# A change to a kernel

A Trainium2 kernel in Tile for eight cores. Each change is traced through the code before it is run; then its result is given, and at the end why.

## The inputs

From the reference program:

~~~python
D_MODEL = 1024
BATCH = 1
SEQ = 1024
DEPTH = 2
CTX_LEN = 256
GRID_W = 64
HGRN_HEADS = 8
HGRN_HEAD_DIM = D_MODEL // HGRN_HEADS
CHUNK = 64
CONV_WIDTH = 3
FFN_HIDDEN = ((8 * D_MODEL + 3 * 256 - 1) // (3 * 256)) * 256
N_HGRN_LAYERS = (DEPTH + 1) // 2
N_CONV_LAYERS = DEPTH // 2
N_MOD = 6
EPS = 1e-6
F_FLOOR = 1e-6
kernel_name = "hybrid_hgrn2_shortconv_dit_trunk"
_drawn_inputs = setup_float32
def setup_float32(seed: int = 0) -> dict:
    key = jax.random.key(0)
    ks = jax.random.split(key, 16)
    d = D_MODEL
    def nrm(k, shape, scale):
        return scale * jax.random.normal(k, shape, jnp.float32)
    return {
        "x": nrm(ks[0], (BATCH, SEQ, d), 1.0),
        "c": nrm(ks[1], (BATCH, d), 1.0),
        "ctx": nrm(ks[2], (BATCH, CTX_LEN, d), 1.0),
        "c_ctx": nrm(ks[3], (d,), 1.0),
        "ada_w": nrm(ks[4], (DEPTH, d, N_MOD * d), 0.5 * d ** -0.5),
        "ada_b": nrm(ks[5], (DEPTH, N_MOD * d), 0.01),
        "norm_w": 1.0 + nrm(ks[6], (DEPTH, 4, d), 0.05),
        "hgrn_w_in": nrm(ks[7], (N_HGRN_LAYERS, d, 5 * d), d ** -0.5),
        "hgrn_w_out": nrm(ks[8], (N_HGRN_LAYERS, d, d), d ** -0.5),
        "hgrn_gnorm": 1.0 + nrm(ks[9], (N_HGRN_LAYERS, HGRN_HEAD_DIM), 0.05),
        "hgrn_lb": 1.0 + nrm(ks[10], (N_HGRN_LAYERS, HGRN_HEADS * HGRN_HEAD_DIM), 0.5),
        "conv_w_in": nrm(ks[11], (N_CONV_LAYERS, d, 3 * d), d ** -0.5),
        "conv_w": nrm(ks[12], (N_CONV_LAYERS, CONV_WIDTH, d), CONV_WIDTH ** -0.5),
        "conv_w_out": nrm(ks[13], (N_CONV_LAYERS, d, d), d ** -0.5),
        "ffn_w_in": nrm(ks[14], (DEPTH, d, 2 * FFN_HIDDEN), d ** -0.5),
        "ffn_w_out": nrm(ks[15], (DEPTH, FFN_HIDDEN, d), FFN_HIDDEN ** -0.5),
    }
def setup_float32(seed=0):
    import zlib
    import numpy as np
    out = dict(_drawn_inputs(seed))
    spreads = {}
    factors = {'ctx': 37.297, 'c_ctx': 26.881, 'hgrn_gnorm': 8.731}
    for name, (base, spread) in spreads.items():
        noise = np.random.default_rng([zlib.crc32(name.encode()), seed]).standard_normal(out[name].shape)
        drawn = base * np.exp(spread * noise) if base else spread * noise
        out[name] = __import__('jax').numpy.asarray(drawn.astype(out[name].dtype))
    for name, factor in factors.items():
        out[name] = (out[name] * factor).astype(out[name].dtype)
    return out
def setup_inputs():
    return {k: jnp.asarray(v).astype(jnp.bfloat16) for k, v in setup_float32(0).items()}
~~~

## The kernel

This version passes the check below.

~~~python
import numpy as np
import ml_dtypes
import concourse.bass as bass
import concourse.tile as tile
from concourse import mybir
from concourse.masks import make_identity
from concourse.libnrt import PhysicalAddress, logical_to_physical_core_id, get_dma_mask_from_physical
A = mybir.AluOpType
AF = mybir.ActivationFunctionType
F32 = mybir.dt.float32
BF = mybir.dt.bfloat16
I32 = mybir.dt.int32
U8 = mybir.dt.uint8
ALL = [list(range(8))]
PSUM = bass.MemoryType.PSUM
EPS = 1e-6
def input_shard_spec():
    return {
        "ffn_w_out": (None, "hbm", None),
        "conv_w_out": (None, "hbm", None),
        "conv_w": (None, None, "hbm"),
    }
def kernel(tc, ins, outs):
    nc = tc.nc
    ii, tt = np.arange(128)[:, None] % 32, np.arange(256)[None, :] % 32
    mask_np = np.zeros((128, 5, 256), np.uint8)
    for l in range(5):
        b = 1 << l
        mask_np[:, l, :] = (ii // (2 * b) == tt // (2 * b)) & (ii // b != tt // b)
    dmask_np = (ii == tt).astype(ml_dtypes.bfloat16)
    mask_d = nc.inline_tensor(mask_np, "mask_c")
    dmask_d = nc.inline_tensor(dmask_np, "dmask_c")
    pid_a = nc.scalar.partition_id()
    V, ACT, PE, PL = nc.vector, nc.scalar, nc.tensor, nc.gpsimd
    pc = tc.alloc_tile_pool(name="pc", bufs=1)
    pH = tc.alloc_tile_pool(name="pH", bufs=1, side="right")
    pA = tc.alloc_tile_pool(name="pA", bufs=1, side="right")
    a2a = pc.tile([128, 8, 128], BF, name="a2a")
    G1 = pc.tile([128, 8, 2, 2], F32, name="G1")
    G2 = pc.tile([128, 8, 10], F32, name="G2")
    hcs = [[pc.tile([128, 2, 8, 64], BF, name=f"hc{s}{h}") for h in range(2)] for s in range(3)]
    yrs = [[[pc.tile([128, 4, 64], BF, name=f"yr{s}{h}{k}") for k in range(2)] for h in range(2)] for s in range(3)]
    hx = [pA.tile([128, 8, 2, 160], BF, name=f"hx{k}") for k in range(4)]
    wf = pc.tile([128, 8, 1024], BF, name="wf")
    barG = pc.tile([128, 8, 1], F32, name="barG")
    shared = [a2a[:], G1[:], G2[:], hx[0][:], hx[1][:], hx[2][:], hx[3][:]] + [t[:, 1] for p in hcs for t in p] + [t[:] for p in yrs for q in p for t in q] + [wf[:], barG[:]]
    ident = pc.tile([128, 128], BF, name="ident")
    make_identity(nc, ident[:])
    mask = pH.tile([128, 5, 256], U8, name="mask")
    dmask = pH.tile([128, 256], BF, name="dmask")
    epsb = pc.tile([128, 1], F32, name="epsb")
    V.memset(epsb[:], EPS)
    ones = pc.tile([128, 128], BF, name="ones")
    V.memset(ones[:], 1.0)
    with tc.collective(replica_groups=ALL, shared_outs=shared, sems=14) as cc:
        semi = iter(range(14))
        p2s = cc.sems[0:6]
        p2i = iter(range(99))
        def p2p(*pairs):
            ss = [p2s[next(p2i) % 6] for _ in pairs]
            for arm in tc.SwitchCoreId([mybir.EngineType.Pool], n=128):
                me = arm.pa
                peer = PhysicalAddress(me.node_id, me.rid, me.pnc ^ 1)
                m = get_dma_mask_from_physical(me.phys, peer.phys)
                for (dst, src), s in zip(pairs, ss):
                    cc.remote_dma(dst, src, remote_sem=s, pid=peer.pnc, routing_id=peer.rid, dma_engine_mask=m)
            for (dst, src), s in zip(pairs, ss):
                cc.wait_inc(s, 16, acquire=[dst])
        OUTK = ([slice(0, 512), slice(512, 1024)], [slice(0, 256), slice(256, 640), slice(640, 1024)])
        def to_first(dst, src, hp, src_h):
            fks = OUTK[src_h]
            ss = [cc.sems[next(semi)] for _ in fks]
            for arm in tc.SwitchCoreId([mybir.EngineType.Pool], n=256):
                base = arm.logical - arm.logical % 8
                nd = arm.pa.node_id
                first = logical_to_physical_core_id(base, nd)
                pa = PhysicalAddress.from_phys(first)
                masks = [get_dma_mask_from_physical(logical_to_physical_core_id(base + r, nd), first) for r in range(1, 8)]
                r = arm.logical % 8
                for fk, s in zip(fks, ss):
                    if r == 0:
                        cc.wait_inc(s, sum(bin(m).count("1") for m in masks), acquire=[dst[hp, 1:8, fk]])
                    else:
                        cc.remote_dma(dst[hp, r, fk], src[hp, fk], remote_sem=s, pid=pa.pnc, routing_id=pa.rid,
                                      dma_engine_mask=masks[r - 1])
        def newton(pool, ss, shape, n, tag, out=None):
            m = pool.tile(shape, F32, name=tag + "m", tag=tag + "m")
            V.tensor_scalar(m[:], ss, 1.0 / n, EPS, A.mult, A.add)
            t = pool.tile(shape, F32, name=tag + "t", tag=tag + "t")
            y = pool.tile(shape, F32, name=tag + "y", tag=tag + "y")
            V.tensor_scalar(y[:].bitcast(I32), m[:].bitcast(I32), -0.5, 0x5f3759df, A.mult, A.add)
            for it in range(2):
                V.scalar_tensor_tensor(t[:], y[:], -0.5, y[:], A.mult, A.mult)
                V.tensor_tensor(t[:], t[:], m[:], A.mult)
                V.scalar_tensor_tensor(y[:] if it == 0 or out is None else out, t[:], 1.5, y[:], A.add, A.mult)
            return y
        ps = tc.alloc_tile_pool(name="ps1", bufs=1, space=PSUM)
        def mmt():
            return ps.tile([128, 512], F32, name="mm", tag="mm", bufs=3)
        def sct(n=64):
            return ps.tile([128, 8, n], F32, name="sc", tag="sc", bufs=2)
        def tpt():
            return ps.tile([128, 1024], BF, name="tp", tag="tp", bufs=3)
        DEPTH = 3
        issued = []
        def raw(i):
            return getattr(i, "ins", i)
        hold = []
        ET = mybir.EngineType
        ms = tc.manual_schedule(engines={ET.PE, ET.Activation, ET.DVE, ET.Pool})
        ms.__enter__()
        def dma(out, in_, depth=DEPTH):
            i = nc.sync.dma_start(out, in_)
            i = getattr(i, "ins", i)
            while hold:
                tc.add_manual_dep(i, hold.pop().name, mybir.DependencyInfo(
                    mybir.DependencyClass.Sync, mybir.DependencyReason.DATA), reason="after the gather is ready")
            if len(issued) >= depth:
                tc.add_manual_dep(i, issued[-depth].name, mybir.DependencyInfo(
                    mybir.DependencyClass.Sync, mybir.DependencyReason.DATA), reason="pace")
            issued.append(i)
        pdma = nc.gpsimd.dma_start
        sdma = nc.sync.dma_start
        cr = pA.tile([16, 128], BF, name="cr")
        sdma(cr[0:8, :], ins["c"][0].rearrange("(j p) -> j p", p=128))
        sdma(cr[8:16, :], ins["c_ctx"][:].rearrange("(j p) -> j p", p=128))
        pid = nc.sync.partition_id()
        par = pid % 2
        ada0 = pA.tile([128, 8, 256], BF, name="ada0", tag="adc", bufs=3)
        adaw = [ins["ada_w"][l].rearrange("(j p) f -> p j f", p=128) for l in range(2)]
        sdma(ada0[:], adaw[0][:, :, bass.ds(pid * 256, 256)])
        xown = pH.tile([128, 1024], BF, name="xown")
        cown = pA.tile([32, 1024], BF, name="cown")
        nc.scalar.dma_start(xown[:], ins["x"][0, bass.ds(pid_a * 128, 128), :])
        nc.scalar.dma_start(cown[:], ins["ctx"][0, bass.ds(pid_a * 32, 32), :])
        nwr = pA.tile([64, 128], BF, name="nwr")
        pdma(nwr[:], ins["norm_w"].rearrange("l n (j p) -> (l n j) p", p=128))
        abr = pA.tile([96, 128], BF, name="abr")
        pdma(abr[:], ins["ada_b"].rearrange("l (j p) -> (l j) p", p=128))
        W = [pA.tile([128, 8, 128], BF, name=f"W{t}") for t in range(5)]
        win = ins["hgrn_w_in"][0].rearrange("(j p) f -> p j f", p=128)
        def wload(t):
            dma(W[t][:], win[:, :, bass.ds(t * 1024 + pid * 128, 128)])
        wload(2)
        cvr = pA.tile([13, 128], BF, name="cvr")
        pdma(cvr[0:12, :], ins["conv_w"][0].rearrange("w (j p) -> (w j) p", p=128))
        pdma(cvr[12:13, :], ins["hgrn_gnorm"][:, :])
        pdma(mask[:], mask_d[:, :, :])
        pdma(dmask[:], dmask_d[:, :])
        def fin_load(l, j0, pool, tag, n=4, depth=DEPTH):
            t = pool.tile([128, n, 2, 1408], BF, name=f"fi{l}{j0}", tag=tag)
            w = ins["ffn_w_in"][l].rearrange("(j p) f -> p j f", p=128)
            for j in range(n):
                for g in range(2):
                    dma(t[:, j, g, :], w[:, j0 + j, bass.ds(par * 1408 + g * 2816, 1408)], depth)
            return [t[:, j] for j in range(n)]
        def ffn_out_load(l, pool, tag, ks=range(0, 11, 2), t=None):
            if t is None:
                t = pool.tile([128, 11, 1024], BF, name=f"fo{l}", tag=tag)
            w = ins["ffn_w_out"][l].rearrange("(j p) f -> p j f", p=128)
            for k in ks:
                dma(t[:, k:min(11, k + 2), :], w[:, k:min(11, k + 2), :])
            return t
        tp = tpt()
        PE.transpose(tp[:, 0:16], cr[:, :], ident[0:16, 0:16])
        csig = pA.tile([128, 16], F32, name="csig")
        ACT.activation(csig[:], tp[:, 0:16], AF.Sigmoid)
        scT = pA.tile([128, 2, 8], BF, name="scT")
        V.tensor_tensor(scT[:].rearrange("p a b -> p (a b)"), tp[:, 0:16], csig[:], A.mult)
        ssx = pA.tile([128, 2], F32, name="ssx")
        V.memset(ssx[:], 1.0)
        xn = pA.tile([128, 1024], BF, name="xn")
        cn = pA.tile([32, 1024], BF, name="cn")
        rx = pA.tile([128, 128], BF, name="rx")
        rc = pA.tile([32, 32], BF, name="rc")
        ACT.activation(xn[:], xown[:], AF.Square, accum_out=ssx[:, 0:1])
        V.scalar_tensor_tensor(cn[:], cown[:], 1.0, cown[:], A.mult, A.mult, accum_out=ssx[0:32, 1:2])
        mp = mmt()
        for blk in range(2):
            for j in range(8):
                PE.matmul(mp[:, blk * 2:blk * 2 + 2], ada0[:, j, blk * 128:(blk + 1) * 128], scT[:, :, j],
                          start=(j == 0), stop=(j == 7))
        m1 = pA.tile([128, 2, 2], F32, name="m1")
        hold.append(raw(ACT.activation(m1[:].rearrange("p a b -> p (a b)"), mp[:, 0:4], AF.Copy)))
        wload(0)
        s = cc.sems[next(semi)]
        inc = cc.remote_dma_broadcast_einops(G1[:], m1[:], remote_sem=s, repeat="R p a b -> S p R a b")
        cc.wait_inc(s, inc, acquire=[G1[:]])
        r = newton(pA, ssx[:], [128, 2], 1024.0, "nx")
        V.tensor_scalar(rx[:], ident[:], r[:, 0:1], None, A.mult)
        V.tensor_scalar(rc[:], ident[0:32, 0:32], r[0:32, 1:2], None, A.mult)
        tp = tpt()
        PE.transpose(tp[:, 0:64], nwr[:, :], ident[0:64, 0:64])
        PE.transpose(tp[:, 64:160], abr[:, :], ident[0:96, 0:96])
        PE.transpose(tp[:, 160:173], cvr[:, :], ident[0:13, 0:13])
        txs = [mmt(), mmt()]
        tcs = [tpt()[:].bitcast(F32) for _ in range(2)]
        for k in range(2):
            for j in range(4 * k, 4 * k + 4):
                PE.matmul(txs[k][:, (j % 4) * 128:(j % 4) * 128 + 128], xown[:, j * 128:(j + 1) * 128], rx[:], start=True, stop=True)
            for j in range(4 * k, 4 * k + 4):
                PE.matmul(tcs[k][:, (j % 4) * 32:(j % 4) * 32 + 32], cown[:, j * 128:(j + 1) * 128], rc[:], start=True, stop=True)
        wt = sct()[:].rearrange("p a b -> p (a b)")
        for _ in range(7):
            PE.matmul(wt, ident[:], xown[:, 0:512], start=True, stop=True)
        cst = pc.tile([128, 173], F32, name="cst")
        ACT.activation(cst[:], tp[:, 0:173], AF.Copy)
        cst2 = cst[:, 160:173]
        nw = cst[:, 0:64].rearrange("p (l n j) -> p l n j", l=2, n=4)
        ab = cst[:, 64:160]
        mod1 = pH.tile([128, 2, 16], F32, name="mod1")
        aS = pH.tile([128, 2, 8], F32, name="aS")
        for c in range(2):
            V.tensor_tensor(mod1[:, c, :], G1[:].rearrange("p r a b -> p (r a) b")[:, :, c], ab[:, 0:16], A.add)
        for c in range(2):
            V.scalar_tensor_tensor(aS[:, c, :], mod1[:, c, 8:16], 1.0, nw[:, 0, 0, :], A.add, A.mult)
        ho = [pA.tile([128, 2, 160], BF, name=f"ho{k}") for k in range(4)]
        for k in range(4):
            for j2 in range(2):
                j = 2 * k + j2
                last = V.tensor_scalar(ho[k][:, j2, 32:160], txs[k // 2][:, (j % 4) * 128:(j % 4 + 1) * 128], aS[:, 0, j:j + 1],
                                       mod1[:, 0, j:j + 1], A.mult, A.add)
                ACT.activation(ho[k][:, j2, 0:32], tcs[k // 2][:, (j % 4) * 32:(j % 4 + 1) * 32], AF.Identity,
                               bias=mod1[:, 1, j:j + 1], scale=aS[:, 1, j:j + 1])
            s = cc.sems[next(semi)]
            inc = cc.remote_dma_broadcast_einops(hx[k][:], ho[k][:], remote_sem=s, repeat="R p a b -> S p R a b")
            cc.wait_inc(s, inc, acquire=[hx[k][:]])
        hold.append(getattr(last, "ins", last))
        dg = [[None] * 4 for _ in range(3)]
        for w_ in range(3):
            for i in range(4):
                t = pc.tile([128, 128], BF, name=f"dg{w_}{i}")
                V.tensor_scalar(t[:], ident[:], cst2[:, w_ * 4 + i:w_ * 4 + i + 1], None, A.mult)
                dg[w_][i] = t
        us = []
        for k in range(2):
            u = pc.tile([128, 2, 66], BF, name=f"u{k}")
            PL.memset(u[:], 0.0)
            us.append(u)
        wload(3)
        wload(1)
        adc = []
        def adc_load(q):
            t = pA.tile([128, 8, 256], BF, name=f"adc{q}", tag="adc", bufs=3)
            if q < 2:
                dma(t[:], adaw[0][:, :, bass.ds(pid * 512 + 2048 + 256 * q, 256)])
            else:
                dma(t[:], adaw[1][:, :, bass.ds(pid * 768 + 256 * (q - 2), 256)])
            adc.append(t)
        adc_load(0)
        adc_load(1)
        wload(4)
        adc_load(2)
        wout = wf
        wo_d = ins["hgrn_w_out"][0].rearrange("(j p) f -> p j f", p=128)
        f0in = fin_load(0, 0, pc, "fA0")
        F = [pH.tile([128, 1280], F32, name=f"F{d}") for d in range(2)]
        K = [pH.tile([128, 1280], BF, name=f"K{d}") for d in range(2)]
        Q = [pH.tile([128, 1024], BF, name=f"Q{d}") for d in range(2)]
        q0 = pH.tile([128, 1024], BF, name="q0")
        vt = pH.tile([128, 10, 128], BF, name="vt")
        gs = pH.tile([128, 8, 128], BF, name="gs")
        hcx = pA.tile([128, 8, 256], BF, name="hcx")
        for k in range(4):
            PL.tensor_copy(hcx[:, 2 * k:2 * k + 2, :].rearrange("p j (r t) -> p j r t", r=8),
                           hx[k][:, :, :, 0:32].rearrange("p r j t -> p j r t"))
        def tok(j, n):
            return hcx[:, j, :] if n == 0 else hx[j // 2][:, 4 * n - 4:4 * n, j % 2, 32:160]
        def tchunk(j, i):
            return hcx[:, j, i * 128:(i + 1) * 128] if i < 2 else hx[j // 2][:, i - 2, j % 2, 32:160]
        def proj_mm(p, t, n, j0, j1):
            for j in range(j0, j1):
                PE.matmul(p[:, 0:256] if n == 0 else p[:], W[t][:, j, :], tok(j, n), start=(j == 0), stop=(j == 7))
        cols = [(0, 256), (256, 768), (768, 1280)]
        def gate_evac(p, d, n):
            lo, hi = cols[n]
            ACT.activation(F[d][:, lo:hi], p[:, 0:hi - lo], AF.Sigmoid)
            ACT.activation(K[d][:, lo:hi], p[:, 0:hi - lo], AF.Sigmoid, scale=-1.0)
            if n == 0:
                V.tensor_scalar(F[d][:, lo:hi], F[d][:, lo:hi], 1e-6, None, A.max)
        def qmul(d, n):
            f = F[d][:, 256 + 512 * n:768 + 512 * n]
            V.scalar_tensor_tensor(Q[d][:, 512 * n:512 * n + 512], f, 1e-6, q0[:, 512 * n:512 * n + 512], A.max, A.mult)
            V.tensor_scalar(f, f, 1e-6, None, A.max)
        P = pH.tile([128, 8, 128], BF, name="P")
        Pc = pH.tile([128, 256], BF, name="Pc")
        Pd = pH.tile([128, 256], BF, name="Pd")
        T = [F[d][:, 256:] for d in range(2)]
        RC = [pH.tile([128, 256], F32, name=f"RC{d}") for d in range(2)]
        one1 = pH.tile([128, 1], F32, name="one1")
        V.memset(one1[:], 1.0)
        KTc = [pH.tile([128, 2, 128], BF, name=f"KTc{d}") for d in range(2)]
        KTx = [F[d][:, 256:768].bitcast(BF).rearrange("p (a b) -> p a b", a=8) for d in range(2)]
        S0 = [pH.tile([128, 128], BF, name=f"S0{d}") for d in range(2)]
        def blocks(lhs, rhs, view=None):
            t = sct(32)
            for c in range(8):
                for q in range(4):
                    o = c * 128 + q * 32
                    ov, rv = t[q * 32:(q + 1) * 32, c, :], rhs[:, o:o + 32]
                    if view is not None:
                        ov, rv = view(ov), view(rv)
                    PE.matmul(ov, lhs[:, 256 + o:256 + o + 32], rv, start=True, stop=True)
            return t[:].rearrange("p a b -> p (a b)")
        def diag(d):
            t = blocks(K[d], q0)
            if d == 0:
                ACT.activation(Pc[:], t, AF.Copy)
            else:
                V.tensor_tensor(Pd[:], t, dmask[:], A.mult)
        def level(d, l):
            b = 1 << l
            def vw(a, k=1 - d):
                return a.rearrange("p (n two b) -> p n two b", two=2, b=b)[:, :, k, :]
            if l < 5:
                t = blocks(K[d], Q[d], vw)
            elif l == 5:
                t = sct(32)
                for c in range(8):
                    for q in (d, d + 2):
                        o = c * 128 + q * 32
                        o2 = c * 128 + (q ^ 1) * 32
                        PE.matmul(t[q * 32:(q + 1) * 32, c, :], K[d][:, 256 + o:256 + o + 32], Q[d][:, o2:o2 + 32],
                                  start=True, stop=True)
            else:
                t = sct(64)
                for c in range(8):
                    o, o2 = c * 128 + d * 64, c * 128 + (1 - d) * 64
                    PE.matmul(t[d * 64:(d + 1) * 64, c, :], K[d][:, 256 + o:256 + o + 64], Q[d][:, o2:o2 + 64],
                              start=True, stop=True)
            n = 1024 // (2 * b)
            tv = T[d].rearrange("p (n two) -> p n two", two=2)
            qv, kv = vw(Q[d][:]), vw(K[d][:, 256:], d)
            if l < 6:
                V.tensor_tensor(qv, qv, tv[:, :, d:d + 1].to_broadcast([128, n, b]), A.mult)
            PL.tensor_tensor(kv, kv, tv[:, :, 1 - d:2 - d].to_broadcast([128, n, b]), A.mult)
            tn = pH.tile([128, n], F32, name=f"T{l}{d}", tag=f"T{l % 2}{d}")
            V.tensor_tensor(tn[:], tv[:, :, 0], tv[:, :, 1], A.mult)
            T[d] = tn[:]
            if l < 5:
                V.copy_predicated(vw(Pc[:]), vw(mask[:, l, :]), vw(t))
            elif l == 5:
                for q in (d, d + 2):
                    ACT.activation(P[q * 32:(q + 1) * 32, :, (q ^ 1) * 32:(q ^ 1) * 32 + 32],
                                   t[q * 32:(q + 1) * 32, :, :], AF.Copy)
            else:
                ACT.activation(P[d * 64:(d + 1) * 64, :, (1 - d) * 64:(1 - d) * 64 + 64], t[d * 64:(d + 1) * 64, :, :], AF.Copy)
                qlast[d] = (qv, tv)
        qlast = [None, None]
        def q_last(d):
            qv, tv = qlast[d]
            PL.tensor_tensor(qv, qv, tv[:, :, d:d + 1].to_broadcast([128, 8, 64]), A.mult)
        def ctx_scan(d):
            if d == 0:
                V.tensor_tensor_scan(RC[0][:, ::-1], F[0][:, 255::-1], one1[:].to_broadcast([128, 256]), 1.0, A.mult, A.mult)
                PL.tensor_tensor(K[0][:, 0:255], K[0][:, 0:255], RC[0][:, 1:256], A.mult)
            else:
                V.tensor_tensor_scan(RC[1][:], F[1][:, 0:256], one1[:].to_broadcast([128, 256]), 1.0, A.mult, A.mult)
                PL.tensor_tensor(K[1][:, 1:256], K[1][:, 1:256], RC[1][:, 0:255], A.mult)
        def ctx_turn(d):
            tp = tpt()
            for i in range(2):
                PE.transpose(tp[:, i * 128:(i + 1) * 128], K[d][:, i * 128:(i + 1) * 128], ident[:])
            ACT.activation(KTc[d][:].rearrange("p a b -> p (a b)"), tp[:, 0:256], AF.Copy)
        def ctx_state(d):
            p = mmt()
            for i in range(2):
                PE.matmul(p[:, 0:128], KTc[d][:, i, :], vt[:, i, :], start=(i == 0), stop=(i == 1))
            ACT.activation(S0[d][:], p[:, 0:128], AF.Copy)
        m2 = pH.tile([128, 10], F32, name="m2")
        xres = pc.tile([128, 8, 128], F32, name="xres")
        def fill_v(i0):
            n = min(4, 10 - i0)
            p = mmt()
            for i in range(n):
                for j in range(8):
                    PE.matmul(p[:, i * 128:(i + 1) * 128], tchunk(j, i0 + i), W[1][:, j, :],
                              start=(j == 0), stop=(j == 7))
                if i == n - 1:
                    ACT.activation(vt[:, i0:i0 + n, :].rearrange("p a b -> p (a b)"), p[:, 0:n * 128], AF.Copy)
                yield
        def fill_g(i0):
            p = tpt()[:].bitcast(F32)
            for i in range(4):
                for j in range(8):
                    PE.matmul(p[:, i * 128:(i + 1) * 128], tchunk(j, 2 + i0 + i), W[4][:, j, :],
                              start=(j == 0), stop=(j == 7))
                if i == 3:
                    ACT.activation(gs[:, i0:i0 + 4, :].rearrange("p a b -> p (a b)"), p, AF.Silu)
                yield
        def fill_m(q):
            p = tpt()[:].bitcast(F32)
            for i in range(2):
                for j in range(8):
                    PE.matmul(p[:, i:i + 1], adc[q][:, j, i * 128:i * 128 + 128], scT[:, 0, j:j + 1],
                              start=(j == 0), stop=(j == 7))
            ACT.activation(m2[:, 2 * q:2 * q + 2], p[:, 0:2], AF.Copy)
            if q < 2:
                adc_load(q + 3)
            if q == 1:
                f0in.extend(fin_load(0, 4, pc, "fA1"))
                for k in range(4):
                    dma(wout[:, 2 * k:2 * k + 2, :], wo_d[:, 2 * k:2 * k + 2, :])
            yield
        def fill_x():
            tp = tpt()
            for j in range(8):
                PE.transpose(tp[:, j * 128:(j + 1) * 128], xown[:, j * 128:(j + 1) * 128], ident[:])
            ACT.activation(xres[:].rearrange("p a b -> p (a b)"), tp[:], AF.Copy)
            yield
        def fillers():
            yield from fill_m(0)
            yield from fill_m(1)
            yield from fill_v(0)
            yield from fill_v(4)
            yield from fill_v(8)
            yield from fill_g(0)
            yield from fill_g(4)
            yield from fill_m(2)
            yield from fill_m(3)
            yield from fill_m(4)
        fillg = fillers()
        def fill(n):
            for _ in range(n):
                next(fillg, None)
        pz = [mmt() for _ in range(3)]
        pq = [sct()[:].rearrange("p a b -> p (a b)") for _ in range(2)]
        for j in range(0, 6, 2):
            for n in (1, 2):
                proj_mm(pz[n], 2, n, j, j + 2)
            for n in range(2):
                proj_mm(pq[n], 0, n + 1, j, j + 2)
        proj_mm(pz[1], 2, 1, 6, 8)
        gate_evac(pz[1], 0, 1)
        proj_mm(pq[0], 0, 1, 6, 8)
        ACT.activation(q0[:, 0:512], pq[0], AF.Copy, scale=128.0 ** -0.5)
        qmul(0, 0)
        proj_mm(pz[2], 2, 2, 6, 8)
        gate_evac(pz[2], 0, 2)
        proj_mm(pq[1], 0, 2, 6, 8)
        ACT.activation(q0[:, 512:1024], pq[1], AF.Copy, scale=128.0 ** -0.5)
        qmul(0, 1)
        pb = mmt()
        proj_mm(pb, 3, 1, 0, 8)
        gate_evac(pb, 1, 1)
        diag(0)
        qmul(1, 0)
        pb = mmt()
        proj_mm(pb, 3, 2, 0, 8)
        gate_evac(pb, 1, 2)
        level(0, 0)
        qmul(1, 1)
        proj_mm(pz[0], 2, 0, 0, 8)
        gate_evac(pz[0], 0, 0)
        level(0, 1)
        diag(1)
        pb = mmt()
        proj_mm(pb, 3, 0, 0, 8)
        gate_evac(pb, 1, 0)
        dump = pH.tile([128, 1], F32, name="dump")
        ACT.activation(dump[:], epsb[:], AF.Silu)
        level(0, 2)
        fill(2)
        level(1, 0)
        fill(2)
        level(0, 3)
        fill(2)
        level(1, 1)
        fill(2)
        ctx_scan(0)
        level(0, 4)
        fill(2)
        level(1, 2)
        fill(2)
        level(0, 5)
        fill(2)
        level(1, 3)
        fill(1)
        level(1, 4)
        level(0, 6)
        fill(2)
        V.tensor_tensor(Pc[:], Pc[:], Pd[:], A.add)
        Pcv = Pc[:].rearrange("p (a b) -> p a b", a=8)
        dS = [{}, {}]
        def k_transposed(d):
            fl = KTx[d].rearrange("p a b -> p (a b)")
            for k in range(2):
                hs = slice(512 * k, 512 * k + 512)
                tp = tpt()
                for i in range(4 * k, 4 * k + 4):
                    o = (i - 4 * k) * 128
                    PE.transpose(tp[:, o:o + 128], K[d][:, 256 + i * 128:256 + (i + 1) * 128], ident[:])
                ACT.activation(fl[:, hs], tp[:, 0:512], AF.Copy)
        def state_in(d):
            orders = list(range(7)) if d == 0 else list(range(7, 0, -1))
            two = [mmt(), mmt()] if d == 0 else [sct()[:].rearrange("p a b -> p (a b)") for _ in range(2)]
            for k, c in enumerate(orders):
                o = two[k // 4][:, (k % 4) * 128:(k % 4) * 128 + 128]
                PE.matmul(o, KTx[d][:, c, :], vt[:, c + 2, :], start=True, stop=True)
                dS[d][c] = o
        SS = [[S0[0]], [S0[1]]]
        def s_step(d, k):
            if k < 7:
                c = k if d == 0 else 7 - k
                Sn = pH.tile([128, 128], BF, name=f"S{d}{k}", tag=f"S{d}", bufs=8)
                V.scalar_tensor_tensor(Sn[:], SS[d][k][:], T[d][:, c:c + 1], dS[d][c], A.mult, A.add)
                SS[d].append(Sn)
        def p_diag(q):
            ACT.activation(P[q * 32:(q + 1) * 32, :, q * 32:(q + 1) * 32], Pcv[q * 32:(q + 1) * 32], AF.Copy)
        level(1, 5)
        p_diag(0)
        p_diag(1)
        k_transposed(0)
        fill(1)
        level(1, 6)
        ctx_scan(1)
        ctx_turn(0)
        fill(1)
        ctx_state(0)
        state_in(0)
        ctx_turn(1)
        for k in range(3):
            s_step(0, k)
        k_transposed(1)
        ctx_state(1)
        q_last(0)
        q_last(1)
        for k in range(3, 5):
            s_step(0, k)
        p_diag(2)
        p_diag(3)
        fill(2)
        ACT.activation(dump[:], epsb[:], AF.Sqrt)
        state_in(1)
        fill(4)
        for k in range(7):
            if k < 2:
                s_step(0, 5 + k)
            s_step(1, k)
        fill(20)
        s = cc.sems[next(semi)]
        inc = cc.remote_dma_broadcast_einops(G2[:], m2[:], remote_sem=s, repeat="R p a -> S p R a")
        cc.wait_inc(s, inc, acquire=[G2[:]])
        pA.release()
        pB = tc.alloc_tile_pool(name="pB", bufs=1, reuse_waits="tile")
        f0out = ffn_out_load(0, pB, "f0out", range(0, 4, 2))
        gn = cst2[:, 12:13]
        sso = pH.tile([128, 8], F32, name="sso")
        srt = pH.tile([128, 8], F32, name="srt")
        ro = pH.tile([128, 8], F32, name="ro")
        junk3 = pH.tile([128, 128], BF, name="junk3")
        og = q0[:].rearrange("p (a b) -> p a b", a=8)
        ogT = P
        fl = ogT[:].rearrange("p a b -> p (a b)")
        def dummy(n):
            for _ in range(n):
                PE.matmul(warm, ident[:], vt[:, 0:4, :], start=True, stop=True)
        pairs = (6, 4, 2, 0)
        warm = sct()[:].rearrange("p a b -> p (a b)")
        ops = [(mmt()[:] if i < 3 else sct()[:].rearrange("p a b -> p (a b)")) for i in range(4)]
        def pair_o(pi, c0):
            for c in (c0 + 1, c0):
                o = ops[pi][:, (c % 2) * 128:(c % 2) * 128 + 128]
                PE.matmul(o, P[:, c, :], vt[:, c + 2, :], start=True, stop=False)
                PE.matmul(o, Q[0][:, c * 128:(c + 1) * 128], SS[0][c][:], start=False, stop=False)
                PE.matmul(o, Q[1][:, c * 128:(c + 1) * 128], SS[1][7 - c][:], start=False, stop=True)
        def pair_a(pi, c0):
            p2 = slice(c0, c0 + 2)
            for c in range(c0, c0 + 2):
                ACT.activation(junk3[:], ops[pi][:, (c % 2) * 128:(c % 2) * 128 + 128], AF.Square, accum_out=sso[:, c:c + 1])
            ACT.activation(srt[:, p2], sso[:, p2], AF.Sqrt, bias=epsb[:], scale=1.0 / 128.0)
            V.tensor_tensor(og[:, p2, :], ops[pi][:, 0:256].rearrange("p (a b) -> p a b", a=2), gs[:, p2, :], A.mult)
        def pair_b(pi, c0):
            p2 = slice(c0, c0 + 2)
            V.reciprocal(ro[:, p2], srt[:, p2])
            tpo = tpt()
            for c in range(c0, c0 + 2):
                V.tensor_scalar(og[:, c, :], og[:, c, :], ro[:, c:c + 1], None, A.mult)
                PE.transpose(tpo[:, (c % 2) * 128:(c % 2) * 128 + 128], og[:, c, :], ident[:])
            tps[pi] = tpo
        tps = [None] * 4
        def pair_c(pi, c0):
            fo = fl[:, c0 * 128:c0 * 128 + 256]
            if pi == 3:
                V.tensor_scalar(fo, tps[pi][:, 0:256], gn, None, A.mult)
            else:
                ACT.activation(fo, tps[pi][:, 0:256], AF.Copy, scale=gn)
        for pi, c0 in enumerate(pairs):
            pair_o(pi, c0)
        dummy(3)
        for pi, c0 in enumerate(pairs):
            pair_a(pi, c0)
            if pi:
                pair_b(pi - 1, c0 + 2)
                dummy(1)
        pair_c(0, 6)
        pair_b(3, 0)
        for pi in range(1, 4):
            pair_c(pi, pairs[pi])
        for _ in fill_x():
            pass
        dummy(5)
        s = cc.sems[next(semi)]
        inc = cc.remote_dma_broadcast_einops(a2a[:], ogT[:], remote_sem=s, rearrange="R p S f -> S p R f")
        cc.wait_inc(s, inc, acquire=[a2a[:]])
        ms.__exit__(None, None, None)
        mL0 = pc.tile([128, 4, 8], F32, name="mL0")
        mL1 = pc.tile([128, 6, 8], F32, name="mL1")
        V.tensor_tensor(mL0[:].rearrange("p a b -> p (a b)").rearrange("p (r k) -> p r k", r=8), G2[:, :, 0:4],
                        ab[:, 16:48].rearrange("p (r k) -> p r k", r=8), A.add)
        V.tensor_tensor(mL1[:].rearrange("p a b -> p (a b)").rearrange("p (r k) -> p r k", r=8), G2[:, :, 4:10],
                        ab[:, 48:96].rearrange("p (r k) -> p r k", r=8), A.add)
        seq = []
        spec = [(mL0[:, 0], nw[:, 0, 1], nw[:, 0, 2], mL0[:, 2], mL0[:, 1]),
                (mL0[:, 3], nw[:, 0, 3], nw[:, 1, 0], mL1[:, 1], mL1[:, 0]),
                (mL1[:, 2], nw[:, 1, 1], nw[:, 1, 2], mL1[:, 4], mL1[:, 3]),
                (mL1[:, 5], nw[:, 1, 3], None, None, None)]
        for k, (g, n1, n2, sc, sh) in enumerate(spec):
            gw = pc.tile([128, 8], F32, name=f"gw{k}")
            V.tensor_tensor(gw[:], g, n1, A.mult)
            av = None
            if n2 is not None:
                av = pc.tile([128, 8], F32, name=f"av{k}")
                V.scalar_tensor_tensor(av[:], sc, 1.0, n2, A.add, A.mult)
            seq.append((gw, av, sh))
        ps.release()
        pH.release()
        pD = tc.alloc_tile_pool(name="pD", bufs=1, side="right", reuse_waits="tile")
        ps = tc.alloc_tile_pool(name="ps2", bufs=1, space=PSUM)
        cwin = pD.tile([128, 8, 3, 512], BF, name="cwin")
        cwo = pD.tile([128, 4, 1024], BF, name="cwo", tag="cwo")
        def conv_load():
            cw = ins["conv_w_in"][0].rearrange("(j p) f -> p j f", p=128)
            for g in range(3):
                for q in range(4):
                    dma(cwin[:, 2 * q:2 * q + 2, g, :], cw[:, 2 * q:2 * q + 2, bass.ds(g * 1024 + par * 512, 512)])
            cwo_d = ins["conv_w_out"][0].rearrange("(j p) f -> p j f", p=128)
            for q in range(4):
                dma(cwo[:, q, :], cwo_d[:, q, :])
        xf = pD.tile([128, 1024], BF, name="xf")
        shx = []
        for k in range(3):
            t = pD.tile([128, 8, 64], BF, name=f"shx{k}")
            PL.tensor_copy(t[:], seq[k][2].unsqueeze(2).to_broadcast([128, 8, 64]))
            shx.append(t)
        def ypt():
            return [ps.tile([128, 4, 2, 64], F32, name="y", tag="y", bufs=4) for _ in range(2)]
        def act_t(name, dt=F32):
            return pD.tile([128, 8, 64], dt, name=name, tag=name, bufs=2)
        def bc(v):
            return v.unsqueeze(2).to_broadcast([128, 8, 64])
        def bc4(v, k):
            return v[:, 4 * k:4 * k + 4].unsqueeze(2).to_broadcast([128, 4, 64])
        def rms_tail(sq, tag, sqrt, res):
            st = ps.tile([128, 64], F32, name="st", tag="st", bufs=1)
            for j in range(8):
                PE.matmul(st[:], ones[:], sq[:, j, :], start=(j == 0), stop=(j == 7))
            r = pD.tile([128, 64], BF, name=tag + "r", tag=tag + "r")
            m = pD.tile([128, 64], F32, name=tag + "m", tag=tag + "m")
            if sqrt:
                ACT.activation(m[:], st[:], AF.Sqrt, bias=epsb[:], scale=1.0 / 1024.0)
                with nc.allow_low_precision(reason="the factor multiplies bf16 values"):
                    V.reciprocal(r[:], m[:])
                yield
            else:
                yield
                V.tensor_scalar(m[:], st[:], 1.0 / 1024.0, EPS, A.mult, A.add)
                t = pD.tile([128, 64], F32, name=tag + "t", tag=tag + "t")
                y = pD.tile([128, 64], F32, name=tag + "y", tag=tag + "y")
                V.tensor_scalar(y[:].bitcast(I32), m[:].bitcast(I32), -0.5, 0x5f3759df, A.mult, A.add)
                for it in range(2):
                    V.scalar_tensor_tensor(t[:], y[:], -0.5, y[:], A.mult, A.mult)
                    V.tensor_tensor(t[:], t[:], m[:], A.mult)
                    V.scalar_tensor_tensor(y[:] if it == 0 else r[:], t[:], 1.5, y[:], A.add, A.mult)
                    yield
            res.append(r[:].unsqueeze(1).to_broadcast([128, 4, 64]))
        def chain(h, stage, yp, sqrt=(False, False)):
            gw, av, sh = seq[stage]
            xr = [xres[:, 4 * k:4 * k + 4, h * 64:(h + 1) * 64] for k in range(2)]
            yg = act_t("yg", BF)
            ygk = [yg[:, 4 * k:4 * k + 4] for k in range(2)]
            ysum = act_t("ysum") if stage else None
            sq = act_t("sq", BF)
            res = []
            if stage == 3:
                xrT = pD.tile([128, 1024], F32, name="xrT", tag="cwo")
                hp = slice(h * 64, h * 64 + 64)
                xb = act_t("xa", BF)
                V.tensor_copy(xb[:], xres[:, :, hp])
                yield
                for k in range(2):
                    tp = ps.tile([128, 512], BF, name="tpx", tag="y", bufs=4)
                    for j in range(4):
                        PE.transpose(tp[hp, j * 128:(j + 1) * 128], xb[:, 4 * k + j, :], ident[:])
                    ACT.activation(xrT[hp, 512 * k:512 * k + 512], tp[hp, :], AF.Copy)
                yield
            for k in range(2):
                if stage:
                    ys = ysum[:, 4 * k:4 * k + 4]
                    V.tensor_tensor(ys, (yp[0] if len(yp) == 1 else yp)[k][:, :, 0, :], yrs[stage - 1][h][k][:], A.add)
                else:
                    ys = yp[k][:, :, 0, :]
                ACT.activation(sq[:, 4 * k:4 * k + 4], ys, AF.Square)
                V.tensor_tensor(ygk[k], ys, bc4(gw, k), A.mult)
                yield
            if stage == 3:
                yield from final(h, yg, sq, xrT, sqrt[0])
                return
            yield from rms_tail(sq, f"na{h}", sqrt[0], res)
            sq = act_t("sq", BF)
            for k in range(2):
                V.tensor_tensor(ygk[k], ygk[k], res[0], A.mult)
                V.tensor_tensor(xr[k], xr[k], ygk[k], A.add)
                ACT.activation(sq[:, 4 * k:4 * k + 4], xr[k], AF.Square)
            t = act_t("xa", BF)
            tk = [t[:, 4 * k:4 * k + 4] for k in range(2)]
            for k in range(2):
                V.tensor_tensor(tk[k], xr[k], bc4(av, k), A.mult)
            yield
            yield from rms_tail(sq, f"nb{h}", sqrt[1], res)
            hc = hcs[stage][h]
            for k in range(2):
                V.tensor_tensor(tk[k], tk[k], res[1], A.mult)
            for k in range(2):
                lastop[0] = V.tensor_tensor(hc[:, 0, 4 * k:4 * k + 4], tk[k], shx[stage][:, 4 * k:4 * k + 4], A.add)
            p2p((hc[:, 1], hc[:, 0]))
        def final(h, yg, sq, xrT, sqrt):
            hp = slice(h * 64, h * 64 + 64)
            ov = outs[0][0].rearrange("(r h p) f -> h p r f", h=2, p=64)[h]
            st = ps.tile([128, 64], F32, name="st", tag="st", bufs=1)[hp, 0:1]
            tps = [ps.tile([128, 512], BF, name="tpf", tag="y", bufs=4) for _ in range(2)]
            def turn(k):
                for j in range(4):
                    PE.transpose(tps[k][hp, j * 128:(j + 1) * 128], yg[:, 4 * k + j, :], ident[:])
            turn(0)
            for j in range(8):
                PE.matmul(st, sq[:, j, :], ones[:, 0:1], start=(j == 0), stop=(j == 7))
            turn(1)
            m, t, y = [pD.tile([128, 1], F32, name=f"fin{i}{h}")[hp, :] for i in range(3)]
            if sqrt:
                ACT.activation(m, st, AF.Sqrt, bias=epsb[hp, :], scale=1.0 / 1024.0)
                V.reciprocal(y, m)
            else:
                yield
                V.tensor_scalar(m, st, 1.0 / 1024.0, EPS, A.mult, A.add)
                V.tensor_scalar(y.bitcast(I32), m.bitcast(I32), -0.5, 0x5f3759df, A.mult, A.add)
                for it in range(2):
                    V.scalar_tensor_tensor(t, y, -0.5, y, A.mult, A.mult)
                    V.tensor_tensor(t, t, m, A.mult)
                    V.scalar_tensor_tensor(y, t, 1.5, y, A.add, A.mult)
                yield
            yr = pD.tile([128, 512], BF, name="yrt", tag="yrt")
            cuts = [(0, 512), (512, 1024)] if h == 0 else [(0, 256), (256, 512), (512, 640), (640, 1024)]
            for lo, hi in cuts:
                if lo >= 512:
                    ACT.activation(yr[hp, lo - 512:hi - 512], tps[1][hp, lo - 512:hi - 512], AF.Copy, scale=y)
            for lo, hi in cuts:
                if lo < 512:
                    V.scalar_tensor_tensor(xf[hp, lo:hi], tps[0][hp, lo:hi], y, xrT[hp, lo:hi], A.mult, A.add)
                else:
                    V.tensor_tensor(xf[hp, lo:hi], yr[hp, lo - 512:hi - 512], xrT[hp, lo:hi], A.add)
            to_first(wf, xf, hp, h)
            nc.sync.dma_start(ov[:, 0, :], xf[hp])
            for fk in OUTK[h]:
                nc.sync.dma_start(ov[:, 1:8, fk], wf[hp, 1:8, fk])
        def outproj(h, stage, wo_t, at, passes, res):
            yp = ypt()
            pairs = []
            n = passes[-1][-1]
            for lo, hi in passes:
                for k in range(2):
                    for j in range(4):
                        jo = 4 * k + j
                        for i in range(lo, hi):
                            PE.matmul(yp[k][:, j].rearrange("p a b -> p (a b)"), wo_t[:, i, jo * 128:(jo + 1) * 128], at[:, i, :],
                                      start=(i == 0 and j == 0), stop=(i == n - 1 and j == 3))
                    if hi == n:
                        ys = pD.tile([128, 4, 64], BF, name="ys", tag="ys", bufs=4)
                        ACT.activation(ys[:], yp[k][:, :, 1, :], AF.Copy)
                        pairs.append((yrs[stage][h][k][:], ys[:]))
                    if k or n == 11:
                        yield
            p2p(*pairs)
            res.append(yp)
        def ffn(h, stage, win_t, at):
            hc = hcs[stage][h]
            for i in range(11):
                p = ps.tile([128, 2, 128], F32, name="f1", tag="f1", bufs=3)
                for g in range(2):
                    for j in range(8):
                        PE.matmul(p[:, g, :].rearrange("p (a b) -> p a b", a=2), win_t[j][:, g, i * 128:(i + 1) * 128],
                                  hc[:, :, j, :], start=(j == 0), stop=(j == 7))
                sg = pD.tile([128, 128], BF, name="sg", tag="sg", bufs=2)
                sl = ACT.activation(sg[:], p[:, 0, :], AF.Silu)
                if stage == 0 and h == 0 and i == 1:
                    hold.append(raw(sl))
                    conv_load()
                    f1in.extend(fin_load(1, 0, pB, "f1in0"))
                    f1in.extend(fin_load(1, 4, pD, "f1in1", 2))
                V.tensor_tensor(at[:, i, :], sg[:], p[:, 1, :], A.mult)
                yield
        f1in, f1out = [], []
        lastop = [None]
        def taps(i, pend, at):
            p, cb, u = pend
            for w_ in range(3):
                PE.matmul(p[:, 3], dg[w_][i][:], u[:, :, w_:w_ + 64], start=(w_ == 0), stop=(w_ == 2))
            V.tensor_tensor(at[:, i, :].rearrange("p (a b) -> p a b", a=2), cb[:], p[:, 3], A.mult)
        def conv(h, stage, at, yp_res):
            hc = hcs[stage][h]
            pend = None
            for i in range(4):
                p = ps.tile([128, 4, 2, 64], F32, name="f1", tag="f1", bufs=3)
                for g in (1, 2, 0):
                    for j in range(8):
                        PE.matmul(p[:, g], cwin[:, j, g, i * 128:(i + 1) * 128],
                                  hc[:, :, j, :], start=(j == 0), stop=(j == 7))
                    if g == 0 and pend is not None:
                        taps(i - 1, pend, at)
                    if g:
                        yield
                cs = pD.tile([128, 2, 64], F32, name="cs", tag="cs", bufs=2)
                ACT.activation(cs[:], p[:, 1], AF.Copy)
                cb = pD.tile([128, 2, 64], F32, name="cb", tag="cb", bufs=2)
                ACT.activation(cb[:], p[:, 0], AF.Copy)
                u = us[i % 2]
                V.tensor_tensor(u[:, :, 1:65], cs[:], p[:, 2], A.mult)
                pend = (p, cb, u)
                yield
            o = outproj(h, stage, cwo, at, ((0, 2), (2, 3), (3, 4)), yp_res)
            next(o)
            yield
            taps(3, pend, at)
            next(o)
            yield
            for _ in o:
                yield
        yps = [ypt(), ypt()]
        def y_half(h):
            for jo in range(8):
                for e in range(8):
                    i = PE.matmul(yps[h][jo // 4][:, jo % 4, 0], wout[:, e, jo * 128:(jo + 1) * 128], a2a[:, e, h * 64:h * 64 + 64],
                                  start=(e == 0), stop=(e == 7))
                    if h == 0 and jo == 0 and e == 0:
                        hold.append(raw(i))
        def run(main, side, at, extra={}):
            for n, _ in enumerate(main):
                if n in extra:
                    extra[n]()
                for _ in range(at.count(n)):
                    next(side, None)
        def seqn(*gs):
            for g in gs:
                yield from g
        def flush(g):
            for _ in g:
                pass
        FP = ((0, 7), (7, 11))
        def at_tile():
            return pD.tile([128, 11, 128], BF, name="at", tag="at", bufs=2)
        dump2 = pD.tile([128, 1], F32, name="dump2")
        bar = pD.tile([128, 1], F32, name="bar")
        with tc.manual_schedule(engines={ET.DVE, ET.Activation, ET.PE, ET.Pool}):
            y_half(0)
            ffn_out_load(0, pB, "f0out", range(4, 11, 2), f0out)
            c0 = chain(0, 0, yps[0], sqrt=(True, True))
            for _ in range(3):
                next(c0)
            y_half(1)
            flush(c0)
            wt = ps.tile([128, 512], F32, name="f1", tag="f1", bufs=3)
            for _ in range(6):
                PE.matmul(wt[:], ident[:], wout[:, 0, 0:512], start=True, stop=True)
            ACT.activation(dump2[:], epsb[:], AF.Silu)
            ACT.activation(bar[:], yps[1][1][:, 3, 0, 63:64], AF.Copy)
            ats = [at_tile(), at_tile()]
            c1 = chain(1, 0, yps[1])
            r0 = []
            run(seqn(ffn(0, 0, f0in, ats[0]), outproj(0, 0, f0out, ats[0], FP, r0)), c1, [0, 0, 2, 3, 4, 5, 7, 8, 9, 10])
            flush(c1)
            s = cc.sems[next(semi)]
            inc = cc.remote_dma_broadcast_einops(barG[:], bar[:], remote_sem=s, repeat="R p a -> S p R a")
            bar_wait = (s, inc)
            r1 = []
            c0 = chain(0, 1, r0[0], sqrt=(False, True))
            load_rest = lambda: f1in.extend(fin_load(1, 6, pc, "fA0", 2))
            def to_sqrt():
                ACT.activation(dump2[:], epsb[:], AF.Sqrt)
            run(seqn(ffn(1, 0, f0in, ats[1]), outproj(1, 0, f0out, ats[1], FP, r1)), c0, [2, 2, 4, 5, 6, 7, 10, 10],
                {10: lambda: (to_sqrt(), load_rest())})
            flush(c0)
            cc.wait_inc(bar_wait[0], bar_wait[1], acquire=[barG[:], wf[:]], block_collective=True)
            c1 = chain(1, 1, r1[0], sqrt=(True, True))
            r0 = []
            run(conv(0, 1, at_tile(), r0), c1, [2, 4, 6, 6, 10, 11])
            flush(c1)
            c0 = chain(0, 2, r0[0], sqrt=(True, True))
            r1 = []
            run(conv(1, 1, at_tile(), r1), c0, [2, 4, 6, 6, 10, 11])
            flush(c0)
            hold.append(raw(lastop[0]))
            f1out.append(ffn_out_load(1, pc, "fA1"))
            ACT.activation(dump2[:], epsb[:], AF.Silu)
            c1 = chain(1, 2, r1[0])
            ats = [at_tile(), at_tile()]
            r0 = []
            run(seqn(ffn(0, 2, f1in, ats[0]), outproj(0, 2, f1out[0], ats[0], FP, r0)), c1, [2, 2, 4, 5, 6, 7, 9, 10, 11, 12])
            flush(c1)
            r1 = []
            c0 = chain(0, 3, r0[0])
            c1 = chain(1, 3, r1, sqrt=(True, True))
            run(seqn(ffn(1, 2, f1in, ats[1]), outproj(1, 2, f1out[0], ats[1], FP, r1)), c0, [0, 1, 2, 3, 5, 6, 7, 7],
                {10: to_sqrt, 11: lambda: next(c1), 12: lambda: next(c1)})
            flush(c0)
            flush(c1)
        ps.release()
        pD.release()
        pB.release()
    pc.release()
~~~

## The check

Each version is built for the chip and then run in the instruction-level simulator with its race detector on. The run must end, and the outputs must be finite and agree with the reference within bounds. A version can fail by a data race, a semaphore race, a deadlock, NaN or inf, wrong values, a read of memory that it has not written, or a refusal by the build. The simulator fills memory that was never written with NaN and refuses most reads of bytes that still belong to an earlier tile. Tile gives a tile its slot at its first write; tiles of one tag take their slots in the order in which the code first writes them, while other ready work may be reordered; a deadlock over slots is found when the kernel is built. The race detector takes semaphore waits and drains, with what follows from them, as order. Queue order serves between TensorE's matmuls and transposes, except in the row-tile case below; on another engine it does not order a compute instruction's write after an earlier compute instruction's read, whatever the distance. It also counts as data races, when nothing orders them, two engines on one PSUM bank and 32-partition quadrant, reads included; two matmuls from different row tiles of one tiling mode into one bank and quadrant; and two Pool instructions in which different Q7 cores both read or both write the same 16 partitions, the cores being counted from each operand's start partition. A wait on an engine's compute instruction covers its earlier compute instructions. Most reads of SBUF or PSUM bytes last written under another tensor's name are refused, padding included.

## Change 1, to the kernel above

~~~diff
--- before.py
+++ after.py
@@ -54,6 +54,7 @@
     V.memset(ones[:], 1.0)
     with tc.collective(replica_groups=ALL, shared_outs=shared, sems=14) as cc:
         semi = iter(range(14))
+        print('SEMBASE')
         p2s = cc.sems[0:6]
         p2i = iter(range(99))
         def p2p(*pairs):
@@ -69,7 +70,7 @@
         OUTK = ([slice(0, 512), slice(512, 1024)], [slice(0, 256), slice(256, 640), slice(640, 1024)])
         def to_first(dst, src, hp, src_h):
             fks = OUTK[src_h]
-            ss = [cc.sems[next(semi)] for _ in fks]
+            ss = [cc.sems[next(semi)] for _ in fks] if src_h else cc.sems[6:8]
             for arm in tc.SwitchCoreId([mybir.EngineType.Pool], n=256):
                 base = arm.logical - arm.logical % 8
                 nd = arm.pa.node_id
@@ -913,6 +914,7 @@
                 {10: to_sqrt, 11: lambda: next(c1), 12: lambda: next(c1)})
             flush(c0)
             flush(c1)
+        print('NEXTSEM', next(semi))
         ps.release()
         pD.release()
         pB.release()
~~~

### Trace

1. The hunks.
 - `print('SEMBASE')` runs while the kernel is being built and touches nothing on the chip.
 - In `to_first`, half 0 now takes `cc.sems[6:8]` instead of two fresh semaphores. Half 1 still draws three from `semi`.
 - `print('NEXTSEM', next(semi))` draws one more number at the end.

2. The draws from `semi`, in code order. G1 takes 0. The four `hx[k]` broadcasts take 1, 2, 3 and 4. G2 takes 5, the `a2a` broadcast takes 6 and `barG` takes 7. Before the change, half 0 took 8 and 9 and half 1 took 10, 11 and 12. Now half 0 takes 6 and 7, half 1 takes 8, 9 and 10, and the last print draws 11. The iterator holds 14 numbers, so `next(semi)` does not run out.

3. Shapes of the call. `fks = OUTK[0]` has two slices, and `cc.sems[6:8]` has two entries, so `zip(fks, ss)` pairs both. `p2s = cc.sems[0:6]` shows that slicing `cc.sems` is accepted. The destinations `wf[hp, r, fk]`, the sources and the masks are unchanged. No tile, tag or bank is altered.

4. Does semaphore 6 or 7 collide with the pairwise transfers? `p2s[next(p2i) % 6]` yields only 0 to 5, so there is no overlap.

5. Semaphore 6 on the first core. Its earlier increments come from the `a2a` broadcast of every core, met by `cc.wait_inc(s, inc, acquire=[a2a[:]])`. Can another core's `to_first` increment arrive before that wait is over? On core r, `to_first` comes after `cc.wait_inc(bar_wait[0], bar_wait[1], acquire=[barG[:], wf[:]], block_collective=True)`, which needs core 0's `bar`. Core 0 fills `bar` from `yps[1][1][:, 3, 0, 63:64]`, the product of matmuls that read `a2a`, so its `a2a` wait is already over. The chain runs from the wait to the matmuls, `bar`, the broadcast, core r's wait and then core r's `to_first`. Semaphore 6 is ordered.

6. Semaphore 7 on the first core. Its earlier increments are the `barG` broadcasts, and the wait on core 0 is that same `bar_wait`. The new increments are those of the first slice pair's partner, `fks[1]` = columns 512 to 1024, sent by cores 1 to 7. Is each of them ordered after core 0's own `barG` wait?

7. Take core 1 first, as core 0's peer by `me.pnc ^ 1`. After the barrier it still exchanges `yrs` and `hc` halves for stages 1 and 2 with core 0. Core 0's sends there follow its `barG` wait, because that wait stands ahead of them with `block_collective=True`. So core 1's increment does come later.

8. Now core 2, whose peer is core 3. Its own `barG` wait shows that all cores have sent `bar`, and that those bytes have reached core 2. It says nothing about the copies that go to core 0. After the barrier, core 2 exchanges only with core 3, through `p2p`, until `to_first`. No later broadcast exists: `barG` is the last one in the code. So no printed line leads from core 0's completed wait on semaphore 7 to core 2's `cc.remote_dma(dst[hp, r, fk], src[hp, fk], remote_sem=s, ...)`.

9. What can happen: core 0 is late, with core 5's `bar` still in flight to it. Cores 2 and 3 finish stages 1 and 2, and core 2 adds its `to_first` counts to core 0's semaphore 7. Those counts can fill the place of core 5's, so core 0's barrier wait can pass early. The Trainium skill, on DMA semaphores, describes this fault: two DMAs in flight that share one semaphore let the later one's completions fill the earlier one's count. The long distance in time is no order. The same gap holds for cores 3 to 7.

10. Before the change, semaphores 8 and 9 had no earlier increment, so there was nothing to confuse. Half 1 now uses 8 to 10, which nobody used earlier, so it is clean. The data in `wf` stay guarded: core 0's `bar` depends on its last `y_half` matmuls, which read `wf`.

11. Weighing. Semaphore 6 closes through the barrier itself. Semaphore 7 is the barrier's own semaphore, and a barrier does not order its own waits on other cores. Simulated timing would likely still give right values, but the detector needs an order that six of the seven senders lack. The forecast is a semaphore race on semaphore 7 of the first core.

Verdict before the run: it fails with a semaphore race (chance of passing: 12 in 100).

### Result

The version failed with a semaphore race.

~~~text
concourse.bass_interp.WorkerRaceCondition: Worker process crashed during simulation: 1 (exit code 1)
Worker 1 raised bass_rust.SemaphoreRace: core 2 (I-5615) increments semaphore 108:collective_7_88 from 32 to 48 and is ordered neither after Pool's earlier waits for it nor after every update those waits counted: on hardware it may be what one of them saw instead.
~~~

## Trying a fix

Steps 6 and 8 found it: `collective_7_88` is slot 7, Pool's wait is `bar_wait`, and core 2's `to_first` send adds 16. The repair needs an unraced second slot. `p2p` still uses 0 to 5, so only 6 is reusable; the second comes from `semi`.

~~~diff
--- before.py
+++ after.py
@@ -71,5 +71,5 @@
         def to_first(dst, src, hp, src_h):
             fks = OUTK[src_h]
-            ss = [cc.sems[next(semi)] for _ in fks] if src_h else cc.sems[6:8]
+            ss = [cc.sems[next(semi)] for _ in fks] if src_h else [cc.sems[6], cc.sems[next(semi)]]
             for arm in tc.SwitchCoreId([mybir.EngineType.Pool], n=256):
                 base = arm.logical - arm.logical % 8
~~~

Half 0 now uses slots 6 and 8, half 1 uses 9 to 11, and the last print draws 12 of 14. Slot 8 has no earlier count. On slot 6 the first core's TensorE wait for `a2a` precedes its `bar`, which every sender's Pool wait counts before `to_first`. The remaining risk is that the first message hid a race on slot 6, or that its second use inside the switch arms miscounts; the order through `bar` makes both unlikely. Chance of passing: 88 in 100.

The patched version passed the check.

The run confirms that slot 6 can be reused here and that a fresh slot for the second slice closes the race; the patched version was not run on a chip. The patch cures the fault and adds no wait. It gives up half of the reuse: half 0 saves one slot instead of two, and the last print draws 12 instead of 11.

## Why change 1 failed

The rule comes from the message: a remote increment must be ordered after the receiver's earlier waits on that semaphore, or after every update that those waits counted. A sender's own passing of the barrier gives neither. Before the change half 0 drew two slots from `semi` that nothing had counted on, so no earlier wait could be confused.

An early barrier pass could release only the first core's later sends. Every core had by then sent its `bar`, and the first core's reads of `wf` still need the cumulative count. On a chip no harm follows from the printed lines, and only the checker objects.

The trace in hindsight. The forecast was right. Step 8 decided it, and the draws of step 2 recount correctly. Steps 7, 8, 9 and the "six of the seven senders" of step 11 rest on logical cores pairing as 0 with 1 and 2 with 3. The code pairs by `me.pnc ^ 1`, and the logical-to-physical map is not printed. The message settles core 2 alone. The patched version, which keeps `cc.sems[6]`, supports step 5. The early pass in step 9 was not seen: the reported increment came on top of the full barrier count.

To carry over. When a collective semaphore is reused for remote sends, check for every sender that its send follows the receiver's own finished wait on it, or every update which that wait counted. A sender's passing of an all-core barrier does not order its send after the receiver's wait on that same barrier's semaphore.
